# A change to a kernel

A Trainium2 kernel in raw Bass. Each change is traced through the code before it is run; then its result is given, and at the end why.

## The inputs

From the reference program:

~~~python
D_MODEL = 1024
BATCH = 1
SEQ = 512
DEPTH = 1
DEC_BATCH = 1
DEC_SEQ = 64
PAST_LEN = 512
CHUNK = 64
Q_BLOCK = 128
EPS = 1e-6
GLA_HEADS = 4
GLA_DK = 32
GLA_DV = 64
GLA_GATE_RANK = 16
GLA_TAU = 16.0
POOL_WINDOWS = (2, 4, 8, 16)
POOL_GROUP = 64
POOL_WIDTH = 256
POOL_HIST = 15
DIFF_HEADS = 4
DIFF_DH = 64
DIFF_DV = 128
MEM_LEN = 256
MEM_HEADS = 4
MEM_DH = 128
N_GROUPS = 4
EXPERTS_PER_GROUP = 4
N_EXPERTS = 16
TOP_K = 2
EXPERT_HIDDEN = 512
GLA_QK = GLA_HEADS * GLA_DK
GLA_V = GLA_HEADS * GLA_DV
DIFF_QK = DIFF_HEADS * 2 * DIFF_DH
DIFF_V = DIFF_HEADS * DIFF_DV
MIX_WIDTH = GLA_V + POOL_WIDTH + DIFF_V
IN_SIZES = (GLA_QK, GLA_QK, GLA_V, GLA_V, GLA_GATE_RANK, POOL_WIDTH, DIFF_QK, DIFF_QK, DIFF_V)
IN_WIDTH = 2 * GLA_QK + 2 * GLA_V + GLA_GATE_RANK + POOL_WIDTH + 2 * DIFF_QK + DIFF_V
kernel_name = 'hybrid_stream_encoder_step'
~~~

The reference program's inputs, by name, type and shape:

~~~text
x_prompt: float32 [1, 512, 1024]
x_sample: float32 [1, 64, 1024]
mem_prompt: float32 [1, 256, 1024]
cache_diff_k: float32 [1, 1, 512, 4, 128]
cache_diff_v: float32 [1, 1, 512, 4, 128]
cache_mem_k: float32 [1, 1, 256, 4, 128]
cache_mem_v: float32 [1, 1, 256, 4, 128]
state_gla: float32 [1, 1, 4, 32, 64]
state_pool: float32 [1, 1, 15, 256]
norm_mix_g: float32 [1, 1024]
w_in: float32 [1, 1024, 2576]
w_gla_a2: float32 [1, 16, 128]
b_gla_a: float32 [1, 128]
gla_norm_g: float32 [1, 64]
pool_w: float32 [1, 4, 64, 64]
pool_scale: float32 [1, 256]
lambda_q1: float32 [1, 64]
lambda_k1: float32 [1, 64]
lambda_q2: float32 [1, 64]
lambda_k2: float32 [1, 64]
diff_norm_g: float32 [1, 128]
w_out: float32 [1, 1024, 1024]
norm_mem_g: float32 [1, 1024]
mem_norm_g: float32 [1, 1024]
w_mem_q: float32 [1, 1024, 512]
w_mem_kv: float32 [1, 1024, 1024]
w_mem_o: float32 [1, 512, 1024]
norm_ffn_g: float32 [1, 1024]
w_router_group: float32 [1, 1024, 4]
b_router_group: float32 [1, 4]
w_router_expert: float32 [1, 1024, 16]
b_router_expert: float32 [1, 16]
w_exp_gate: float32 [1, 16, 1024, 512]
w_exp_up: float32 [1, 16, 1024, 512]
w_exp_down: float32 [1, 16, 512, 1024]
final_norm_g: float32 [1024]
~~~

## The kernel

This version passes the check below. Parts that the changes do not touch are left out, as marked.

~~~python
import math
from contextlib import ExitStack
import concourse.bass as bass
from concourse import mybir
F32 = mybir.dt.float32
F32R = mybir.dt.float32r
BF16 = mybir.dt.bfloat16
I32 = mybir.dt.int32
ALU = mybir.AluOpType
ACT = mybir.ActivationFunctionType
AX = mybir.AxisListType
P = 128
D = 1024
KB = D // P
SEQ, DEC, PAST, MEM = 512, 64, 512, 256
TOK = SEQ + DEC
TILES = 5
ROWS = [P, P, P, P, DEC]
# ... lines 19 to 27 left out
GROUPS, PER, E = 4, 4, 16
HID = 512
EXP_CLAMP = 40.0
UNIT = 4 * 512
# ... lines 32 to 35 left out
EMPTY = 2047
# ... lines 37 to 50 left out
    seen, out, bank = {"A": 0, "V": 0}, {}, 1
    for n, (key, who, *named) in enumerate(plan):
        place = named[0] if named else 1 - bank
        bank = place if place < 2 else bank
# ... lines 55 to 59 left out
def projection_plan():
    plan = [(("G", t), row_reader(t), (0, 1, 2, 3, 0)[t]) for t in range(TILES)]
# ... lines 62 to 67 left out
    for t in range(TILES):
        beside = [(("w_out", c, t - 1), "V", 1) for c in range(2)] if t else [(("memv", i), "A", 1) for i in range(2)]
        plan += beside[:1] + [(("diff_o", t), "V", 0)] + beside[1:] if t == TILES - 1 else beside + [(("diff_o", t), "V", 0)]
    plan += [(("w_out", c, TILES - 1), "V", 1 - c) for c in range(2)]
    plan += [(("mem_q", 0), "A")]
    for t in range(TILES):
        plan += [(("mem_q", t + 1), row_reader(t + 1))] if t + 1 < TILES else []
        plan += [(("w_mem_o", 0, t - 1), "V")] if t else []
        plan += [(("w_mem_o", 1, t - 1), "V")] if t == TILES - 1 else []
        plan += [(("mem_o", t), "V")]
        plan += [(("w_mem_o", 1, t - 1), "V")] if t and t < TILES - 1 else []
# ... lines 79 to 85 stand in the diff
def transpose_plan():
    plan = [(("G", t), "V", 0) for t in range(TILES)]
    plan += [(("R", g), "A", 1 - g) for g in range(2)]
    plan += [(("U", t), "A", 1) for t in range(TILES)]
    plan += [(("K", t), "A", 1) for t in range(TILES)]
    plan += [(("kend", g), "V", g) for g in range(2)]
# ... lines 92 to 110 left out
    plan = []
# ... lines 112 to 119 left out
    plan = [(("gate",), "V")] + [(("kv", g), "V") for g in range(3)]
# ... lines 121 to 128 left out
PJ, TR, SC = numbered(projection_plan()), numbered(transpose_plan()), numbered(score_plan())
# ... lines 130 to 134 left out
def layer_program(nc, A, O):
    ctx = ExitStack()
    with ctx:
        def sem(name):
            return ctx.enter_context(nc.semaphore(name))
# ... lines 140 to 144 left out
        h3_rows = nc.dram_tensor("h3_rows", (TOK, D), F32).ap()
# ... lines 146 to 148 left out
        def at(name, off, shape, dt=F32):
            return nc.alloc_sbuf_tensor_at(name, shape, dt, offset=off)
        def put(name, shape, dt=F32):
            size = math.prod(shape[1:]) * (2 if dt == BF16 else 4)
            off, place[0] = place[0], place[0] + (size + 31) // 32 * 32
            return at(name, off, shape, dt)
# ... lines 155 to 157 left out
        ident = put("ident", [P, P])
# ... lines 159 to 165 left out
        before = put("before", [P, P], BF16)
        onesb = put("onesb", [P, P], BF16)
        eidx = put("eidx", [P, E])
        tokid = put("tokid", [P, 2, TILES, 2], I32)
        chosen = put("chosen", [P, TILES, E], BF16)
# ... lines 171 to 179 stand in the diff
        small = put("small", [P, 2])
        tiny = put("tiny", [P, 48])
        extra_i = put("extra_i", [1, MAX_EXTRA + 1], I32)
        idx_extra = put("idx_extra", [P, 2], I32)
# ... lines 184 to 205 left out
        R_H = region(16384)
# ... lines 207 to 213 left out
        scratch = at("scratch", R_H, [P, 4096])
        R_MG, R_Q, R_K = region(9216), region(9216), region(9216)
# ... lines 216 to 228 left out
        R_MK, R_MV = region(4096), region(4096)
# ... lines 230 to 236 left out
        R_F = region(52480)
# ... lines 238 to 251 left out
        S = at("S", R_S, [P, 9, GH * GV])
# ... lines 253 to 286 left out
        wh = [at(f"wh{i}", off, [P, UNIT], F32R) for i, off in enumerate(
            (R_MG, R_ROW, R_RING + 6 * 4 * UNIT, R_RING + 7 * 4 * UNIT))]
        wl = [at(f"wl{i}", off, [P, UNIT], F32R) for i, off in enumerate((R_Q, R_K, R_MV, R_F))]
        xgh = at("xgh", R_F + 8192, [P, 2, KB, P], F32R)
        y = at("y", R_F + 16384, [P, 2, D])
        xg = at("xg", R_F + 24576, [P, 2, D])
        xgl = at("xgl", R_F + 32768, [P, 2, KB, P], F32R)
# ... lines 294 to 305 left out
        pj = [pb("pj0"), pb("pj1")]
        tr = [pb("tr_v"), pb("tr_a")]
        sc = ctx.enter_context(nc.psum_tensor("scores", [P, 4 * 512], F32))
# ... lines 309 to 315 left out
        hot5, m5, k5 = scratch[:, 840:940], scratch[:, 940:965], scratch[:, 965:990]
        r160 = scratch[:, 664:824]
        r20 = [scratch[:, 100 + 20 * i:120 + 20 * i].rearrange("p (t n) -> p t n", t=TILES) for i in range(6)]
        r5 = [scratch[:, 220 + 5 * i:225 + 5 * i] for i in range(7)]
        r80 = [scratch[:, 260 + 80 * i:340 + 80 * i].rearrange("p (t n) -> p t n", t=TILES) for i in range(4)]
        rank4 = scratch[:, 590:594]
# ... lines 322 to 333 stand in the diff
        px = [sc[:, 0:512], sc[:, 512:1024]]
        py = [sc[:, 1024:1536], sc[:, 1536:2048]]
# ... lines 336 to 362 left out
        pj_full, pj_act, pj_dve = sem("pj_full"), sem("pj_act"), sem("pj_dve")
# ... lines 364 to 366 left out
        dve_step, act_step, pool_step = sem("dve_step"), sem("act_step"), sem("pool_step")
# ... lines 368 to 380 left out
        hi_done, lo_done, pe_unit = sem("hi_done"), sem("lo_done"), sem("pe_unit")
        xt_done, xh_done, xl_done = sem("xt_done"), sem("xh_done"), sem("xl_done")
        sg_done, h_done, ht_done, hh_done, hl_done = (sem(n) for n in ("sg_done", "h_done", "ht_done", "hh_done", "hl_done"))
        y_done, out_ready, last_sum, last_ready = sem("y_done"), sem("out_ready"), sem("last_sum"), sem("last_ready")
        xg_in, y_out = ([sem(n + "0"), sem(n + "1")] for n in ("xg_in", "y_out"))
        acc_in = [sem(f"acc_in{t}") for t in range(TILES)]
        out_stored, last_in, last_out = sem("out_stored"), sem("last_in"), sem("last_out")
# ... lines 388 to 393 stand in the diff
        END_ORDER = list(range(TILES + 2))
        RS = {k: n for n, k in enumerate(
# ... lines 396 to 423 left out
        def pj_read(eng, key):
            read_out(eng, PJ, pj_act, pj_dve, key)
# ... lines 426 to 462 left out
        def _(sp):
            def unit(n):
                return A["dense"][n, :, 0:4 * DENSE[n][3]]
            def dense_load(n):
                if n >= DRING:
                    sp.wait_ge(pj_full, PJ[UNIT_USER[n - DRING]][0] + 1)
# ... lines 469 to 502 left out
            sp.wait_ge(pj_full, PJ[("Q", 1)][0] + 1)
# ... lines 504 to 521 left out
            def load(n_slot, free, name, e, part):
                free()
                src = A[name][part, e if isinstance(e, int) else bass.ds(e, 1)]
# ... lines 525 to 527 left out
            def step_load(e, j, last=False):
                name, who, part = step_unit(j, last)
                n = 6 * e + j + 2
                def free():
# ... lines 532 to 538 stand in the diff
                            tr_read(sp, ("x2", TILES - 1, g))
                    else:
                        sp.wait_ge(lo_done, n - (RING - 1))
                load(n % RING, free, name, e + who, part)
            def acc_store(t):
                pj_read(sp, ("w_mem_o", 1, t))
                sp.dma_start(acc_rows[P * t:P * t + ROWS[t], :], x_tile(t)).then_inc(acc_out, 16)
            for n in range(2):
                load(n, lambda: sp.wait_ge(pj_full, PJ[("mem_q", 4)][0] + 1), "w_exp_gate", 0, n)
            for e in range(E):
                for j in range(4 if e == E - 1 else 6):
# ... lines 550 to 552 left out
                    if e == 0 and j == 4:
                        for t in range(3, TILES):
                            acc_store(t)
                        sp.dma_start(gfin[:, :], A["final_norm_g"].unsqueeze(0).to_broadcast([P, D])).then_inc(gfin_in, 16)
# ... lines 557 to 563 left out
            sp.wait_ge(lo_done, NMOE - 6)
# ... lines 565 to 572 left out
            with sp.If(rounds > 0):
                sp.wait_ge(out_stored, 16 * TILES)
                with sp.Fori(0, rounds) as i:
                    e = sp.value_load(extra_i[0:1, bass.ds(i, 1)], min_val=0, max_val=E - 1)
                    for k in range(6):
                        name, part = ("w_exp_gate", "w_exp_up", "w_exp_down")[k // 2], k % 2
                        load(k, lambda: sp.wait_ge(lo_done, NMOE + 6 * i + (k - 5)), name, e, part)
# ... lines 580 to 588 left out
        def _(pool):
            steps = [0]
            def link(ins):
                steps[0] += 1
                ins.then_inc(pool_step, 1)
                pool.wait_ge(pool_step, steps[0])
# ... lines 595 to 608 left out
            ready(pool.affine_select(out=before[:, :], in_=before[:, :], compare_op=ALU.is_ge, fill=0.0, base=-1,
                                     pattern=[[1, P]], channel_multiplier=-1))
            ready(pool.memset(onesb[:, :], 1.0))
            ready(pool.memset(neghalf[:, :], -0.5))
            link(pool.memset(own[:, :], 0.0))
            for h in range(GH - 1):
                link(pool.memset(own[GK * h:GK * (h + 1), GV * h:GV * (h + 1)], 1.0))
# ... lines 616 to 624 stand in the diff
                link(pool.memset(hide_q[DH * m:DH * m + 1, 0:CH], 1.0))
            ready(pool.memset(hide_k[:, :], -1e30))
            link(pool.memset(keep, 1.0))
# ... lines 628 to 667 left out
            for g, win in enumerate((win_a, win_b, win_a, win_b)):
# ... lines 669 to 671 left out
                pool.tensor_tensor(ext[rows, b, 16:W], win[rows, b, 16:W], ext[rows, b, 16:W], ALU.subtract)\
# ... lines 673 to 677 left out
            for key in list(RS)[6 + TILES:RS[("end", END_COLS[0])]]:
                root(key)
# ... lines 680 to 688 stand in the diff
            def scatter(b, idx):
                pool.indirect_dma_start(acc_rows, bass.IndirectOffsetOnAxis(ap=idx, axis=0), y[:, b, :], None,
# ... lines 691 to 697 stand in the diff
            pool.wait_ge(acc_out, 16 * TILES)
            for e in range(E - 2):
                pool.wait_ge(xt_done, 2 * e + 2)
                gather(e % 2, idx_sb[:, e + 2:e + 3])
# ... lines 702 to 704 left out
                scatter(e % 2, idx_sb[:, e:e + 1])
            def sums(dst, e, landed):
                pool.indirect_dma_start(dst, None, acc_rows, bass.IndirectOffsetOnAxis(ap=idx_sb[:, e:e + 1], axis=0),
                                        bounds_check=TOK - 1, oob_is_err=False).then_inc(landed, 16)
            def out_scatter(rows, rows_idx, dec_idx):
                pool.indirect_dma_start(O[0][0], bass.IndirectOffsetOnAxis(ap=rows_idx, axis=0), rows, None,
                                        bounds_check=SEQ - 1, oob_is_err=False).then_inc(last_out, 16)
                pool.indirect_dma_start(O[1][0], bass.IndirectOffsetOnAxis(ap=dec_idx, axis=0), rows, None,
                                        bounds_check=DEC - 1, oob_is_err=False).then_inc(last_out, 16)
# ... lines 714 to 729 left out
            with pool.If(rounds > 0):
                pool.wait_ge(table_empty, 16)
                pool.wait_ge(slots_ready, 1)
                for i in range(2):
                    for t in range(TILES):
                        r = ROWS[t]
                        pool.indirect_dma_start(slots, bass.IndirectOffsetOnAxis(ap=slot_i[0:r, i, t:t + 1], axis=0),
                                                tokid[0:r, i, t, :], None, bounds_check=SLOT_ROWS - 1,
                                                oob_is_err=False).then_inc(table_out, 16)
# ... lines 739 to 744 left out
                with pool.Fori(0, rounds) as i:
                    pool.wait_ge(xt_done, 2 * E + 2 * i)
# ... lines 747 to 764 left out
        def _(act):
            steps = [0]
            def link(ins):
                steps[0] += 1
                ins.then_inc(act_step, 1)
                act.wait_ge(act_step, steps[0])
            def split_hi(e, b, j):
                n = 6 * e + j + 2
                s4 = n % WR
                act.wait_ge(moe_in[n % RING], 16 * (n // RING + 1))
                if not fixed(6 * e + j + 2 if isinstance(e, int) else e, WR):
                    act.wait_ge(pe_unit, 6 * e + (j - 1))
                act.activation(wh[s4][:, :], moe_raw[n % RING][:, :], ACT.Copy).then_inc(hi_done, 1)
# ... lines 778 to 794 left out
            def w_high(n):
                name, r, _, w = DENSE[n]
                slot = w_hi[:, n % DRING, 0:4 * w]
                if n in (MQ_UNIT, MQ_UNIT + 1):
                    act.wait_ge(mq_in[n - MQ_UNIT], 16 + 16 * (n - MQ_UNIT))
                    act.wait_ge(pj_full, PJ[UNIT_USER[n - DRING]][0] + 1)
# ... lines 801 to 818 left out
            def pj_out(key, dst, scale=None, at=None):
                act.wait_ge(pj_full, PJ[key][0] + 1)
# ... lines 821 to 946 left out
            for t in range(TILES):
                if t in (2, 3):
                    w_high(8 + t)
                if t < 4:
                    pj_out(("V", t), vrow[:, t, :], rs[:, 1, t:t + 1]).then_inc(pj_act, 1)
# ... lines 952 to 959 left out
            def pool_high(n):
                key, b = POOL_USES[n], POOL_USES[n][1]
                act.wait_ge(pj_full, PJ[key][0] + 1)
# ... lines 963 to 977 left out
            for t in range(TILES):
                j, r = PJ[("gla_o", t)][3], ROWS[t]
                act.wait_ge(pj_full, PJ[("gla_o", t)][0] + 1)
                if t:
                    act.wait_ge(ms_dve, t)
                act.activation(gla_sq[0:r, :], pj[j][0:r, 0:256], ACT.Square, scale=0.125).then_inc(sq_act, 1)
# ... lines 984 to 1008 left out
            def mixd_high(t):
                if t:
                    act.wait_ge(pj_full, PJ[("w_out", 1, t - 1)][0] + 1)
# ... lines 1012 to 1028 left out
            for s, (t, h) in enumerate(STEPS):
# ... lines 1030 to 1039 left out
                if h == HEADS - 1:
                    act.wait_ge(pj_full, PJ[("diff_o", t)][0] + 1)
# ... lines 1042 to 1050 left out
            act.wait_ge(pj_full, PJ[("diff_o", 4)][0] + 1)
# ... lines 1052 to 1088 left out
            def h3_out_of(t):
                act.wait_ge(h3_ready, t + 1)
                act.dma_start(h3_rows[P * t:P * t + ROWS[t], :], h3[0:ROWS[t], t % 2, :]).then_inc(h3_out[t % 2], 16)
# ... lines 1092 to 1097 left out
            act.dma_start(gffn[:, :], A["norm_ffn_g"].to_broadcast([P, D])).then_inc(gffn_in, 16)
            exps_m(0)
            for t in range(TILES):
                if t + 1 < TILES:
# ... lines 1102 to 1114 stand in the diff
                if t:
                    x2_square(t - 1)
            def logits_out(t):
# ... lines 1118 to 1122 left out
            logits_out(2)
            x2_out(TILES - 1)
            h3_out_of(TILES - 2)
# ... lines 1126 to 1132 stand in the diff
                act.activation(v, v, ACT.Exp).then_inc(route_exp, 1)
            act.activation(small[0:1, 1:2], neghalf[0:1, 0:1], ACT.Silu)
            def x_hi(e, b):
                for g in range(2):
                    act.wait_ge(xt_done, 2 * e + (g + 1))
                    if not fixed(e, 2):
                        act.wait_ge(pe_unit, 6 * e - 8)
                    act.activation(xgh[:, b, 4 * g:4 * g + 4, :], px[g].rearrange("p (k q) -> p k q", k=4),
                                   ACT.Copy).then_inc(xh_done, 1)
            def silu(e, bank, units):
                act.wait_ge(pe_unit, units)
# ... lines 1144 to 1146 left out
            def hid_hi(e, b, units=None):
                act.wait_ge(ht_done, e + 1)
                if not fixed(e, 2):
                    act.wait_ge(pe_unit, 6 * e - 4)
                act.activation(hTh[:, b, :, :], ph[:, :].rearrange("p (k q) -> p k q", k=4), ACT.Copy)\
                    .then_inc(hh_done, 1)
            def y_evac(g, b, c, units, stores):
                act.wait_ge(pe_unit, units)
# ... lines 1155 to 1160 left out
            def step(e, b, last=False):
                first = fixed(e, 1)
# ... lines 1163 to 1173 left out
                if not first:
                    y_evac(gsl[:, e - 1:e], 1 - b, 1, 6 * e + 2, None)
                for j in range(3, 9):
# ... lines 1177 to 1186 stand in the diff
                end_square(t)
            act.wait_ge(next_sum, 1)
# ... lines 1189 to 1193 left out
            with act.If(rounds > 0):
                y_evac(1.0, 1, 0, NMOE - 1, 8 * E - 16)
                y_evac(1.0, 1, 1, NMOE, None)
                with act.Fori(0, rounds) as i:
                    r, units = i + E, 6 * i + NMOE
                    act.wait_ge(pe_unit, units)
                    x_hi(r, 0)
                    for k in range(6):
# ... lines 1202 to 1204 left out
                        if k >= WR:
                            act.wait_ge(pe_unit, units + (k - 3))
                        act.activation(wh[k % WR][:, :], moe_raw[k][:, :], ACT.Copy).then_inc(hi_done, 1)
# ... lines 1208 to 1217 left out
        def _(dve):
            steps = [0]
            def link(ins):
                steps[0] += 1
                ins.then_inc(dve_step, 1)
                dve.wait_ge(dve_step, steps[0])
            def tt(out, a, b, op):
                return dve.tensor_tensor(out, a, b, op)
            def tr_wait(key):
                dve.wait_ge(tr_full, TR[key][0] + 1)
            def split_lo(e, b, j):
                n = 6 * e + j + 2
                s4 = n % WR
                dve.wait_ge(hi_done, n + 1)
                tt(wl[s4][:, :], moe_raw[n % RING][:, :], wh[s4][:, :].bitcast(F32), ALU.subtract).then_inc(lo_done, 1)
            def low_T(key, dst, hi, n, r=P):
# ... lines 1234 to 1236 left out
                tt(dst, src, hi.bitcast(F32), ALU.subtract).then_inc(tr_dve, 1)
            def w_low(n, ks=range(4)):
# ... lines 1239 to 1243 left out
                if name in GAIN_OF:
                    for k in ks:
                        dve.wait_ge(w_hi_done, 4 * n + k + 1)
                        dve.scalar_tensor_tensor(out=w_lo[:, n % DRING, w * k:w * k + w], in0=srcs[k],
                                                 scalar=gains[:, GAIN_OF[name], r // P + k:r // P + k + 1],
                                                 in1=w_hi[:, n % DRING, w * k:w * k + w].bitcast(F32),
                                                 op0=ALU.mult, op1=ALU.subtract).then_inc(w_lo_done, 1)
                else:
                    dve.wait_ge(w_hi_done, 4 * n + 4)
                    tt(w_lo[:, n % DRING, 0:4 * w], raw[:, n % DRING, 0:4 * w], w_hi[:, n % DRING, 0:4 * w].bitcast(F32),
                       ALU.subtract).then_inc(w_lo_done, 4)
# ... lines 1255 to 1260 left out
            def x_half_low(t, g, n):
                ks = slice(4 * g, 4 * g + 4)
                dve.wait_ge(xT_hi_done, n)
                tt(xT_lo[:, t, ks, :], xT_raw[:, t, ks, :], xT_hi[:, t, ks, :].bitcast(F32), ALU.subtract).then_inc(xT_lo_done, 1)
            def x_low(t):
                dve.wait_ge(xT_hi_done, t + 4)
                if t < 4:
                    dst, src, hi = xT_lo[:, t], xT_raw[:, t], xT_hi[:, t]
                else:
                    dst, src, hi = xT_pack[:, :, DEC:P], xsT_raw, xT_pack[:, :, 0:DEC]
                tt(dst[:, :, :], src[:, :, :], hi[:, :, :].bitcast(F32), ALU.subtract).then_inc(xT_lo_done, 1)
            def fold(key, scale, *parts):
                j = PJ[key][3]
                dve.wait_ge(pj_full, PJ[key][0] + 1)
                for i, (dst, cs) in enumerate(parts):
# ... lines 1276 to 1280 left out
                    else:
                        ins.then_inc(pj_dve, 1)
# ... lines 1283 to 1410 left out
            def head_norm(key, width, dst, gain_bc, ready, free_key):
# ... lines 1412 to 1419 left out
                dve.wait_ge(pj_dve, PJ[free_key][2] + 1)
# ... lines 1421 to 1434 left out
            def pool_low(h):
                key, b = POOL_USES[h], POOL_USES[h][1]
                dst, hi = ((plT_lo[:, b, :], plT_hi[:, b, :]), (plT_pack[:, b, DEC:P], plT_pack[:, b, 0:DEC]))[h % 2]
                dve.wait_ge(high_done, HIGH[key] + 1)
                dve.scalar_tensor_tensor(out=dst, in0=pj_of(key)[:, 0:(SEQ, DEC)[h % 2]], scalar=pscale[:, b:b + 1],
                                         in1=hi.bitcast(F32), op0=ALU.mult, op1=ALU.subtract).then_inc(pj_dve, 1)
# ... lines 1441 to 1496 left out
            def add_rows(name, c, t, dst, src):
                j, r, h = PJ[(name, c, t)][3], ROWS[t], slice(512 * c, 512 * c + 512)
                dve.wait_ge(pj_full, PJ[(name, c, t)][0] + 1)
                if t < 4:
                    tt(dst[:, t, h], pj[j][:, :], src[:, t, h], ALU.add).then_inc(pj_dve, 1)
                else:
                    link(tt(dst[0:r, t, h], pj[j][0:r, :], src[0:r, t, h], ALU.add))
                    tt(dst[0:r, t, h], pj[j][r:P, :], dst[0:r, t, h], ALU.add).then_inc(pj_dve, 1)
# ... lines 1505 to 1547 left out
            def mem_o_low(t):
# ... lines 1549 to 1552 left out
                tt(dst, src, omT_hi[:, t % 2, :, 0:r].bitcast(F32), ALU.subtract).then_inc(pj_dve, 1)
            def logits(t):
                r, j = ROWS[t], PJ[("router", t)][3]
                dve.wait_ge(pj_full, PJ[("router", t)][0] + 1)
                dve.wait_ge(rs_ready, RS[("x2", t)] + 1)
                dve.scalar_tensor_tensor(out=lg[0:r, t, :], in0=pj[j][0:r, 0:20], scalar=rs[0:r, 3, t:t + 1],
                                         in1=br[0:r, :], op0=ALU.mult, op1=ALU.add).then_inc(pj_dve, 1)
# ... lines 1560 to 1584 left out
            for t in range(TILES):
                r = ROWS[t]
                sc_read(dve, ("mem", t))
# ... lines 1588 to 1593 stand in the diff
                if t + 1 == TILES - 1:
                    dve.wait_ge(tr_full, TR[("mq", 2)][0] + 1)
                    dve.wait_ge(rs_ready, RS[("x1", 4)] + 1)
                    fold(("mem_q", 4), rs[0:DEC, 2, 4:5], (rowbuf[0:DEC, 0, :], slice(0, 512)))
                if t:
                    add_rows("w_mem_o", 0, t - 1, X, xw)
# ... lines 1600 to 1606 stand in the diff
                    x1_T(t + 2)
                if t + 1 < TILES:
                    max_m(t + 1)
# ... lines 1610 to 1631 left out
            dve.wait_ge(pj_dve, PJ[("router", 4)][2] + 1)
            def bc(ap, n):
                return ap.unsqueeze(len(ap.shape)).to_broadcast(list(ap.shape) + [n])
            first = eidx[:, 0:4]
# ... lines 1636 to 1654 left out
            tt(hot1, all5[:, :, 1:5, :], bc(group, 4), ALU.mult)
            first_best(by_group(r80[0]), r20[3], r20[4], hot2, rank_g)
            link(tt(hot2, hot2, bc(group, 4), ALU.mult))
            tt(chosen[:, :, :], r80[1], r80[2], ALU.add).then_inc(chosen_ready, 1)
            for i in range(2):
# ... lines 1660 to 1672 stand in the diff
            dve.wait_ge(pj_full, PJ[("entries",)][0] + 1)
            parts = pj[PJ[("entries",)][3]][:, 0:2 * E].rearrange("p (c e) -> p c e", c=2)
            link(dve.tensor_scalar(listed, parts[:, 0], -64.0, float(EMPTY), ALU.mult, ALU.add))
            tt(idx_sb[:, :], listed, parts[:, 1], ALU.subtract).then_inc(pj_dve, 1)
            link(tt(r20[3], r20[3], group, ALU.mult))
            dve.tensor_reduce(r5[3], r20[3], AX.X, ALU.add).then_inc(route_arg, 1)
            link(dve.tensor_copy(posc, pj[PJ[("pos",)][3]][:, 0:96]))
            pos, cnt = posc[:, 0:80].rearrange("p (t e) -> p t e", e=E), posc[:, 80:96]
# ... lines 1681 to 1688 left out
            link(dve.tensor_copy(gpart[:, 0], gate[:, :, :]))
            link(tt(grest, gate[:, :, :], gpart[:, 0], ALU.subtract))
# ... lines 1691 to 1697 stand in the diff
                       bc(gpart[:, :, i, :].rearrange("p c t -> p t c"), E), ALU.mult)
                    ins = tt(gheld[:, i, :, 3, :], r80[i + 1], chosen[:, :, E - 1:E].to_broadcast([P, TILES, E]), ALU.mult)
                ins.then_inc(gheld_ready, 1)
                dve.tensor_copy(tokid[:, :, :, 1].bitcast(F32), gate[:, :, :])
            def gates_out():
                dve.wait_ge(pj_full, PJ[("gates",)][0] + 1)
                parts = py[0][:, 0:4 * E].rearrange("p (c e) -> p c e", c=4)
                link(dve.tensor_copy(gsl[:, :], parts[:, 0]))
                link(tt(gsl[:, :], gsl[:, :], parts[:, 1], ALU.add))
                link(dve.tensor_copy(idx_f[:, 0:1], parts[:, 3, E - 2:E - 1]))
                tt(gsl[:, :], gsl[:, :], parts[:, 2], ALU.add).then_inc(pj_dve, 1)
# ... lines 1709 to 1716 left out
            def extra_lists(part):
                if part == 0:
                    dve.wait_ge(pj_dve, PJ[("gates",)][2] + 1)
# ... lines 1720 to 1725 left out
                if part == 2:
# ... lines 1727 to 1729 left out
                    dve.tensor_copy(last_tok[:, :], idx_sb[:, E - 1:E].to_broadcast([P, P])).then_inc(last_tok_ready, 1)
# ... lines 1731 to 1752 left out
            def x_lo(e, b):
                for g in range(2):
                    dve.wait_ge(xh_done, 2 * e + (g + 1))
                    tt(xgl[:, b, 4 * g:4 * g + 4, :], px[g].rearrange("p (k q) -> p k q", k=4),
                       xgh[:, b, 4 * g:4 * g + 4, :].bitcast(F32), ALU.subtract).then_inc(xl_done, 1)
            def hidden(e, units):
                dve.wait_ge(sg_done, e + 1)
                dve.wait_ge(pe_unit, units)
# ... lines 1761 to 1767 left out
            def hid_lo(e, b):
                dve.wait_ge(hh_done, e + 1)
                tt(hTl[:, b, :, :], ph[:, :].rearrange("p (k q) -> p k q", k=4),
                   hTh[:, b, :, :].bitcast(F32), ALU.subtract).then_inc(hl_done, 1)
            def step(e, b, last=False):
# ... lines 1773 to 1781 left out
                for j in range(3, 9):
# ... lines 1783 to 1786 left out
                    if e == E - 2 and j == 6:
                        dve.wait_ge(last_tok_T, 1)
                        dve.tensor_scalar(shared[:, :], px[0][:, 0:P], next_tok, None, ALU.is_equal).then_inc(shared_ready, 1)
# ... lines 1790 to 1805 left out
            def last_add(c):
                h = slice(512 * c, 512 * c + 512)
                dve.wait_ge(pe_unit, NMOE - 1 + c)
# ... lines 1809 to 1819 stand in the diff
            for t in range(1, TILES):
                out_tile("end", t)
# ... lines 1822 to 1827 left out
            with dve.If(rounds > 0):
                with dve.Fori(0, rounds) as i:
                    r, units = i + E, 6 * i + NMOE
                    x_lo(r, 0)
                    for k in range(6):
# ... lines 1833 to 1835 left out
                        tt(wl[k % WR][:, :], moe_raw[k][:, :], wh[k % WR][:, :].bitcast(F32), ALU.subtract)\
                            .then_inc(lo_done, 1)
# ... lines 1838 to 1841 left out
        def _(pe):
# ... lines 1843 to 1847 left out
            def mm(out, lhsT, rhs, start, stop):
                return pe.matmul(out, lhsT, rhs, start=start, stop=stop, skip_group_check=True)
# ... lines 1850 to 1856 left out
            def project(key, t, hi, lo, units, w, part=None):
# ... lines 1858 to 1869 left out
                if part != 0:
                    ins.then_inc(pj_full, 1)
# ... lines 1872 to 1900 left out
            def gate_logits():
# ... lines 1902 to 1905 left out
                mm(half(("gate",))[:, 512:TOK], wa2[:, :], gaT[:, 512:TOK], True, True).then_inc(sc_full, 1)
# ... lines 1907 to 1946 left out
            def gla_out(t):
# ... lines 1948 to 1956 left out
                ins.then_inc(pj_full, 1)
# ... lines 1958 to 1966 left out
            def pool_map(n):
# ... lines 1968 to 1971 left out
                mm(pj_of(POOL_USES[n])[:, 0:w], poolw[:, b, :], ext[:, b, c0:c0 + w], True, True).then_inc(pj_full, 1)
# ... lines 1973 to 2042 left out
            for s, (t, h) in enumerate(STEPS):
# ... lines 2044 to 2067 left out
                if h == HEADS - 1:
                    ins.then_inc(pj_full, 1)
# ... lines 2070 to 2085 left out
            def mem_q(t):
                for g in range(2):
                    tr_read(pe, ("x1", t, g))
                hi, lo = (lambda k: x1T_hi[:, t % 2, k, :]), (lambda k: x1T_lo[:, t % 2, k, :])
# ... lines 2090 to 2102 left out
            def w_mem_o(c, t):
                hi, lo = (lambda k: omT_hi[:, t % 2, k, :]), (lambda k: omT_lo[:, t % 2, k, :])
                pj_read(pe, ("mem_o", t))
                project(("w_mem_o", c, t), t, hi, lo if t < 4 else None, (MO_UNIT + c,), 512)
            def router(t):
# ... lines 2108 to 2112 left out
                ins.then_inc(pj_full, 1)
# ... lines 2114 to 2120 left out
            for t in range(TILES):
# ... lines 2122 to 2143 left out
                ins.then_inc(pj_full, 1)
# ... lines 2145 to 2164 left out
            def logits_T(t):
                j = claim("pj", PJ, PJ_KEYS, ("router", t), pj_act, pj_dve)
                sc_read(pe, ("lt", t))
                pe.transpose(pj[j][0:ROWS[t], 0:20], lgT[:, t - 2, 0:ROWS[t]], ident[0:20, 0:20]).then_inc(pj_full, 1)
            def keep_warm(n):
                pe.wait_ge(hi_done, 1)
                for _ in range(n):
                    mm(py[1], wh[0][:, 0:P], wh[0][:, 0:512], True, True)
# ... lines 2173 to 2180 left out
            keep_warm(17)
            pe.wait_ge(chosen_ready, 1)
            j = claim("pj", PJ, PJ_KEYS, ("pos",), pj_act, pj_dve)
            mm(pj[j][:, 0:96], onesb[:, :], hide_q[:, CH:CH + 32].unsqueeze(1).to_broadcast([P, 3, 32]), True, False)
            for i in range(TILES):
                r = ROWS[i]
                mm(pj[j][:, E * i:E * i + E], before[0:r, :], chosen[0:r, i, :], False, False)
# ... lines 2188 to 2203 stand in the diff
                    for t in range(TILES):
                        r = ROWS[t]
                        ins = mm(py[0][:, 0:4 * E], placed[0:r, i, t, :], gheld[0:r, i, t].rearrange("p v e -> p (v e)"),
                                 i == 0 and t == 0, i == 1 and t == TILES - 1)
                ins.then_inc(pj_full, 1)
            def x_turn(e, buf, landed):
                pe.wait_ge(xg_in[buf], landed)
                for g in range(2):
                    if not fixed(e, 1):
                        pe.wait_ge(xl_done, 2 * e + (g - 1))
                    for k in range(4):
                        ins = pe.transpose(px[g][:, P * k:P * k + P], xg[:, buf, P * (4 * g + k):P * (4 * g + k) + P],
                                           ident[:, :])
                    ins.then_inc(xt_done, 1)
# ... lines 2218 to 2221 left out
            def split_mm(out, hi, lo, slot, start, stop):
# ... lines 2223 to 2227 left out
                ins.then_inc(pe_unit, 1)
            def gate_or_up(bank, buf, part, slot, split):
                pe.wait_ge(lo_done, split)
                split_mm(bank[:, :], xgh[:, buf, 4 * part:4 * part + 4, :], xgl[:, buf, 4 * part:4 * part + 4, :], slot,
                         part == 0, part == 1)
# ... lines 2233 to 2239 left out
            def down(e, c, buf, slot, split):
# ... lines 2241 to 2244 left out
                pe.wait_ge(lo_done, split)
                split_mm(py[c], hTh[:, buf, :, :], hTl[:, buf, :, :], slot, not is_step(e, E - 1), True)
            def step(e, b, last=False):
                s4 = lambda j: (2 + 6 * b + j) % WR
                first = fixed(e, 1)
                if not last:
                    x_turn(e + 1, 1 - b, 8 * e + (16 if b == 0 else 24))
                if not first:
# ... lines 2253 to 2258 stand in the diff
                        pe.wait_ge(last_tok_ready, 1)
                        pe.transpose(px[0][:, 0:P], last_tok[:, :], ident[:, :]).then_inc(last_tok_T, 1)
                    if not first:
                        pe.wait_ge(sg_done, e)
                    for part in range(2):
                        gate_or_up(pg[1 - b], 1 - b, part, s4(2 + part), 6 * e + (5 + part))
# ... lines 2265 to 2270 left out
                if first:
                    pj_read(pe, ("gates",))
# ... lines 2273 to 2284 stand in the diff
                for b in range(2):
                    step(2 * i + b, b)
# ... lines 2287 to 2345 left out
    arrays, ins, laid = {}, {}, laid_out(_np, inputs)
# ... lines 2347 to 2349 left out
        ins[name] = nc.dram_tensor(f"in_{name}", a.shape, mybir.dt.from_np(a.dtype), kind="ExternalInput").ap()
# ... lines 2351 to 2354 left out
~~~

## The check

Each version is built for the chip and then run in the instruction-level simulator with its race detector on. The run must end, and the outputs must be finite and agree with the reference within bounds. A version can fail by a data race, a semaphore race, a deadlock, NaN or inf, wrong values, a read of memory that it has not written, or a refusal by the build. The simulator fills memory that was never written with NaN and refuses most reads of bytes that still belong to an earlier tile.

## Change 1, to the kernel above

~~~diff
--- before.py
+++ after.py
@@ -79,7 +79,7 @@
         plan += [(("router", t - 3), "V")] if t >= 3 else []
     plan += [(("w_mem_o", c, TILES - 1), "V") for c in range(2)]
     plan += [(("router", t), "V") for t in range(2, TILES)]
-    plan += [(("pos",), "V"), (("entries",), "V"), (("gates",), "V")]
+    plan += [(("pos",), "V"), (("first",), "V", 3), (("entries",), "V"), (("gates",), "V")]
     return plan
 def key_blocks(t):
     return t + 1 if t < 4 else 5
@@ -171,9 +171,12 @@
         empty = put("empty", [P, 2 * SLOT_ROWS // P], I32)
         gate = put("gate", [P, 2, TILES])
         slot_i = put("slot_i", [P, 2, TILES], I32)
-        lane = put("lane", [P, P])
+        lane = put("lane", [P, P + 1])
         entry = put("entry", [P, TILES, 2])
         idx_sb = put("idx_sb", [P, E], I32)
+        idx_first = put("idx_first", [P, 2], I32)
+        first_base = put("first_base", [P, 2])
+        twice = put("twice", [P, TILES, 2], BF16)
         idx_dec = put("idx_dec", [P, 1], I32)
         idx_next = put("idx_next", [P, 2], I32)
         gsl = put("gsl", [P, E])
@@ -322,12 +325,14 @@
         more, upto, base, ones16 = (scratch[:, 600 + 16 * i:616 + 16 * i] for i in range(4))
         r8x16 = scratch[0:1, 680:680 + MAX_EXTRA * E].rearrange("p (i e) -> p i e", e=E)
         placed = at("placed", R_H + 4096, [P, 2, TILES, P], BF16)
+        placed_first = at("placed_first", R_H + 7936, [P, TILES, P], BF16)
         held = at("held", R_H + 9728, [P, 2, TILES, 2, E], BF16)
         gheld = at("gheld", R_H + 6656, [P, 2, TILES, 4, E], BF16)
         gpart = at("gpart", R_H + 11328, [P, 3, 2, TILES], BF16)
         grest = scratch[:, 2810:2820].rearrange("p (i t) -> p i t", i=2)
         idx_f = scratch[:, 2996:3001]
         listed = scratch[:, 2760:2760 + E]
+        key_first, listed_first = scratch[:, 2780:2780 + TILES], scratch[:, 2790:2792]
         posc, posi = scratch[:, 2640:2736], [scratch[:, 2740 + 5 * i:2745 + 5 * i] for i in range(2)]
         extra_f = scratch[0:1, 820:820 + MAX_EXTRA]
         pg, pu, ph = pj, tr[0], tr[1]
@@ -388,6 +393,7 @@
         next_in, next_sum, next_ready = sem("next_in"), sem("next_sum"), sem("next_ready")
         last_tok_ready, last_tok_T, shared_ready = sem("last_tok_ready"), sem("last_tok_T"), sem("shared_ready")
         acc_again, out_again = sem("acc_again"), sem("out_again")
+        half_in = sem("half_in")
         y_all, xg_clear, place_ready, gheld_ready = sem("y_all"), sem("xg_clear"), sem("place_ready"), sem("gheld_ready")
         END_COLS = [(0, 1), (1, 3), (3, TILES), (TILES, TILES + 1), (TILES + 1, TILES + 2)]
         AGAIN_COLS = [(0, 3), (3, TILES)]
@@ -532,7 +538,7 @@
                     if n < 6:
                         sp.wait_ge(pj_full, PJ[("mem_q", 4) if n < 4 else ("w_mem_o", 1, 4)][0] + 1)
                     elif n < RING:
-                        sp.wait_ge(xg_in[0], 16)
+                        sp.wait_ge(half_in, 16)
                         sp.wait_ge(acc_out, 16 * TILES)
                         sp.wait_ge(h3_ready, TILES)
                         for g in range(2):
@@ -616,9 +622,12 @@
             ready(pool.memset(own[GK * 3:P, GV * 3:], 1.0))
             ready(pool.iota(eidx[:, :], [[1, E]], base=0, channel_multiplier=0, allow_small_or_imprecise_dtypes=True))
             ready(pool.iota(tokid[:, :, :, 0], [[0, 2], [P, TILES]], base=0, channel_multiplier=1))
-            link(pool.iota(lane[:, :], [[1, P]], base=0, channel_multiplier=0, allow_small_or_imprecise_dtypes=True))
+            link(pool.iota(lane[:, :], [[1, P + 1]], base=0, channel_multiplier=0, allow_small_or_imprecise_dtypes=True))
             link(pool.iota(entry[:, :, 0], [[-2, TILES]], base=30, channel_multiplier=0, allow_small_or_imprecise_dtypes=True))
             link(pool.iota(entry[:, :, 1], [[0, TILES]], base=127, channel_multiplier=-1, allow_small_or_imprecise_dtypes=True))
+            link(pool.tensor_scalar(twice[:, :, :], entry[:, :, :], 2.0, None, ALU.mult))
+            for c in range(2):
+                link(pool.memset(first_base[:, c:c + 1], 2.0 * EMPTY + c))
             ready(pool.memset(empty[:, :], EMPTY))
             link(pool.memset(hide_q[:, :], 0.0))
             for m in range(2):
@@ -680,9 +689,15 @@
             pj_read(pool, ("w_mem_o", 1, TILES - 1))
             pool.memset(xg[:, :, :], 0.0).then_inc(xg_clear, 1)
             pool.wait_ge(xg_clear, 1)
-            pj_read(pool, ("entries",))
             pool.wait_ge(h3_out[0], 16 * 3)
             pool.wait_ge(h3_out[1], 16 * 2)
+            pj_read(pool, ("first",))
+            halves = h3_rows.rearrange("t (c d) -> (t c) d", c=2)
+            for c in range(2):
+                pool.indirect_dma_start(xg[:, 0, 512 * c:512 * c + 512], None, halves,
+                                        bass.IndirectOffsetOnAxis(ap=idx_first[:, c:c + 1], axis=0), bounds_check=2 * TOK - 1,
+                                        oob_is_err=False).then_inc((xg_in[0], half_in)[c], 16)
+            pj_read(pool, ("entries",))
             def gather(b, idx):
                 pool.indirect_dma_start(xg[:, b, :], None, h3_rows, bass.IndirectOffsetOnAxis(ap=idx, axis=0),
                                         bounds_check=TOK - 1, oob_is_err=False).then_inc(xg_in[b], 16)
@@ -691,7 +706,6 @@
                                         bounds_check=TOK - 1, oob_is_err=False, compute_op=ALU.add).then_inc(y_out[b], 16)
             def mark(n):
                 return pool.tensor_tensor(pool_mark[:, n:n + 1], neghalf[0:1, 0:1], neghalf[0:1, 1:2], ALU.add)
-            gather(0, idx_sb[:, 0:1])
             gather(1, idx_sb[:, 1:2])
             pool.memset(xs[:, :], 0.0).then_inc(xg_clear, 1)
             pool.wait_ge(xg_clear, 2)
@@ -1102,13 +1116,15 @@
                     mq_out(t + 1)
                 tr_out(("pm", t, 0), pmT[:, t % 2, 0:4, 0:ROWS[t]], heads_view(tr[1], 4, ROWS[t]))
                 if t == TILES - 1:
-                    split_hi(0, 0, -2)
+                    split_hi(0, 0, -1)
                 act.wait_ge(pj_full, PJ[("mem_o", t)][0] + 1)
                 high(("mem_o", t), omT_hi[:, t % 2, :, 0:ROWS[t]], heads_view(pj[PJ[("mem_o", t)][3]], 4, ROWS[t]))
                 if t + 2 < TILES:
                     x1_high(t + 2)
                 if t + 1 < TILES:
                     exps_m(t + 1)
+                if t == TILES - 2:
+                    split_hi(0, 0, -2)
                 if t >= 2:
                     h3_out_of(t - 2)
                     x2_out(t - 2)
@@ -1126,7 +1142,7 @@
             logits_out(3)
             logits_out(4)
             h3_out_of(TILES - 1)
-            for j in (-1, 0, 1):
+            for j in range(2):
                 split_hi(0, 0, j)
             for i, v in enumerate((r20[1], r5[3])):
                 act.wait_ge(route_arg, i + 1)
@@ -1177,10 +1193,11 @@
                     if j == 6:
                         hid_hi(e, b)
                     split_hi(e, b, j)
+                if first:
+                    pj_read(act, ("gates",))
                 y_evac(gsl[:, e:e + 1], b, 0, 6 * e + 7, 8 * e - 8 * b)
             x_hi(0, 0)
             split_hi(0, 0, 2)
-            pj_read(act, ("gates",))
             for e in range(E):
                 step(e, e % 2, last=e == E - 1)
             for t in range(3, TILES):
@@ -1588,6 +1605,8 @@
                 link(dve.reciprocal(nrec[0:r, t % 2, :], psumm[0:r, t % 2, :]))
                 tt(probm[0:r, t % 2, :, :], probm[0:r, t % 2, :, :],
                    nrec[0:r, t % 2, :].unsqueeze(2).to_broadcast([r, MH, MEM]), ALU.mult).then_inc(pm_ready, 1)
+                if t == TILES - 1:
+                    split_lo(0, 0, -2)
                 tr_wait(("pm", t, 1))
                 dve.tensor_copy(pmT[:, t % 2, 4:8, 0:r], tr[0][:, :].rearrange("p (h q) -> p h q", h=4)[:, :, 0:r])\
                     .then_inc(tr_dve, 1)
@@ -1600,7 +1619,7 @@
                 if t + 1 < TILES:
                     q_T(t + 1)
                 else:
-                    split_lo(0, 0, -2)
+                    split_lo(0, 0, -1)
                     add_rows("w_mem_o", 1, t - 1, X, xw)
                 mem_o_low(t)
                 if t + 2 < TILES:
@@ -1660,13 +1679,22 @@
                 ins = tt(held[:, i], r80[i + 1].unsqueeze(2).to_broadcast([P, TILES, 2, E]), bc(entry[:, :, :], E), ALU.mult)
             link(ins)
             dve.wait_ge(pj_full, PJ[("pos",)][0] + 1)
+            pos_first = pj[PJ[("pos",)][3]][:, 0:80].rearrange("p (t e) -> p t e", e=E)[:, :, 0]
+            link(dve.scalar_tensor_tensor(out=key_first, in0=pos_first, scalar=1.0, in1=chosen[:, :, 0], op0=ALU.add,
+                                          op1=ALU.mult))
+            tt(placed_first[:, :, :], lane[:, 1:P + 1].unsqueeze(1).to_broadcast([P, TILES, P]), bc(key_first, P), ALU.is_equal)\
+                .then_inc(place_ready, 1)
             both = scratch[:, 340:500].rearrange("p (i n) -> p i n", i=2)
             at_pos = pj[PJ[("pos",)][3]][:, 0:80].unsqueeze(1).to_broadcast([P, 2, 80])
             tt(r160.rearrange("p (i n) -> p i n", i=2), both, at_pos, ALU.mult).then_inc(pj_dve, 1)
+            dve.wait_ge(pj_full, PJ[("first",)][0] + 1)
+            link(dve.scalar_tensor_tensor(out=listed_first, in0=px[1][:, 0:1].to_broadcast([P, 2]), scalar=-64.0,
+                                          in1=first_base[:, :], op0=ALU.mult, op1=ALU.add))
+            tt(idx_first[:, :], listed_first, px[1][:, 1:2].to_broadcast([P, 2]), ALU.subtract).then_inc(pj_dve, 1)
             dve.wait_ge(pj_dve, PJ[("pos",)][2] + 1)
             link(dve.tensor_reduce(scratch[:, 2740:2750], r160.rearrange("p (n e) -> p n e", e=E), AX.X, ALU.add))
             for i in range(2):
-                tt(placed[:, i], lane[:, :].unsqueeze(1).to_broadcast([P, TILES, P]), bc(posi[i], P), ALU.is_equal)\
+                tt(placed[:, i], lane[:, 0:P].unsqueeze(1).to_broadcast([P, TILES, P]), bc(posi[i], P), ALU.is_equal)\
                     .then_inc(place_ready, 1)
             tt(r20[1], lg[:, :, 0:4], bc(group_max, 4), ALU.subtract).then_inc(route_arg, 1)
             link(tt(r20[3], r20[3], best, ALU.subtract))
@@ -1691,7 +1719,6 @@
             link(dve.tensor_copy(gpart[:, 1], grest))
             link(tt(grest, grest, gpart[:, 1], ALU.subtract))
             link(dve.tensor_copy(gpart[:, 2], grest))
-            split_lo(0, 0, -1)
             def gates_held():
                 for i in range(2):
                     tt(gheld[:, i, :, 0:3, :], r80[i + 1].unsqueeze(2).to_broadcast([P, TILES, 3, E]),
@@ -1809,11 +1836,11 @@
                 dve.wait_ge(last_in, 16)
                 tt(xs[:, h], xs[:, h], py[c], ALU.add).then_inc(last_sum, 1)
             x_lo(0, 0)
-            gates_held()
             for j in range(3):
                 split_lo(0, 0, j)
-                if j == 1:
-                    gates_out()
+                if j == 0:
+                    gates_held()
+            gates_out()
             dve.wait_ge(gfin_in, 16)
             for e in range(E):
                 step(e, e % 2, last=e == E - 1)
@@ -2188,16 +2215,22 @@
                 ins = mm(pj[j][:, E * i + E:96], onesb[0:r, :],
                          chosen[0:r, i, :].unsqueeze(1).to_broadcast([r, TILES - i, E]), False, i == TILES - 1)
             ins.then_inc(pj_full, 1)
-            keep_warm(6)
+            keep_warm(3)
+            pe.wait_ge(place_ready, 1)
+            for t in range(TILES):
+                r = ROWS[t]
+                ins = mm(px[1][:, 0:2], placed_first[0:r, t, :], twice[0:r, t, :], t == 0, t == TILES - 1)
+            ins.then_inc(pj_full, 1)
+            keep_warm(9)
             j = claim("pj", PJ, PJ_KEYS, ("entries",), pj_act, pj_dve)
             for i in range(2):
-                pe.wait_ge(place_ready, i + 1)
+                pe.wait_ge(place_ready, i + 2)
                 for t in range(TILES):
                     r = ROWS[t]
                     ins = mm(pj[j][:, 0:2 * E], placed[0:r, i, t, :], held[0:r, i, t].rearrange("p v e -> p (v e)"),
                              i == 0 and t == 0, i == 1 and t == TILES - 1)
             ins.then_inc(pj_full, 1)
-            keep_warm(22)
+            keep_warm(8)
             def gates():
                 pe.wait_ge(gheld_ready, 1)
                 for i in range(2):
@@ -2253,6 +2286,8 @@
                     pe.wait_ge(h_done, e)
                 for part in range(2):
                     gate_or_up(pu, b, part, s4(part), 6 * e + (3 + part))
+                    if first and part == 0:
+                        gates()
                 if not last:
                     pe.wait_ge(xl_done, 2 * e + 4)
                     if is_step(e, E - 2):
@@ -2273,12 +2308,26 @@
                 for c in range(2):
                     j = (2 if last else 4) + c
                     down(e, c, b, s4(j), 6 * e + (3 + j))
-            x_turn(0, 0, 16)
+            def half_turn(g):
+                pe.wait_ge((xg_in[0], half_in)[g], 16)
+                for k in range(4):
+                    ins = pe.transpose(px[g][:, P * k:P * k + P], xg[:, 0, P * (4 * g + k):P * (4 * g + k) + P], ident[:, :])
+                ins.then_inc(xt_done, 1)
+            half_turn(0)
             pj_read(pe, ("entries",))
             for part in range(2):
+                pe.wait_ge(xh_done, part + 1)
+                pe.wait_ge(lo_done, part + 1)
+                for k in range(4):
+                    w, hi = slice(512 * k, 512 * k + 512), xgh[:, 0, 4 * part + k, :]
+                    mm(pg[0][:, :], hi, wh[part][:, w], part == 0 and k == 0, False)
+                    mm(pg[0][:, :], hi, wl[part][:, w], False, False)
+                if part == 0:
+                    half_turn(1)
                 pe.wait_ge(xl_done, part + 1)
-                gate_or_up(pg[0], 0, part, part, part + 1)
-            gates()
+                for k in range(4):
+                    ins = mm(pg[0][:, :], xgl[:, 0, 4 * part + k, :], wh[part][:, 512 * k:512 * k + 512], False, part == 1 and k == 3)
+                ins.then_inc(pe_unit, 1)
             for e in range(2):
                 step(e, e)
             with pe.Fori(1, E // 2 - 1) as i:
~~~

### Trace

1. Hunks in order.
- Projection plan: key ("first",) at place 3 between pos and entries.
- SBUF: `lane` to P+1 columns; new `idx_first`, `first_base`, `twice`.
- Scratch: new `placed_first` at R_H+7936, `key_first`, `listed_first`.
- New semaphore `half_in`; SP waits on it instead of `xg_in[0]`.
- Pool setup: iota of 129 columns, `twice`, `first_base`.
- Pool gather for expert 0: two half-row gathers into `xg[:, 0]`, incrementing `xg_in[0]` and `half_in`; the old gather is removed.
- ACT: `split_hi(0,0,-2)` moves to t=3, `-1` to t=4; the late loop keeps 0 and 1; the gates read moves into step 0.
- DVE: `split_lo` of -2 and -1 move to t=4; `placed_first` and `idx_first` are added; `gates_held` and `gates_out` move later.
- PE: a matmul into px[1], changed warm-up counts, `half_turn`, expert 0's gate split into high and low parts, `gates()` inside step 0.

2. Plan arithmetic. `bank = place if place < 2 else bank` leaves the alternation alone for place 3. From `w_out 1` at place 0: mem_q0→1, mem_q1→0, mem_o0→1. t=1: mem_q2→0, w0→1, mem_o1→0, w1→1. t=2 is the same. t=3: mem_q4→0, w0→1, mem_o3→0, w1→1, router0→0. t=4: w(0,3)→1, w(1,3)→0, mem_o4→1, router1→0. Then w(0,4)→1, w(1,4)→0, routers 2,3,4→1,0,1, pos→0, first→3, entries→1, gates→0. The PE increments pj_full in the order pos, first, entries, gates, and DVE increments pj_dve in the same order. Counts agree. Pos sits in pj[0].

3. Scratch bytes relative to R_H: placed 4096–6656, gheld 6656–7936, placed_first 7936–9216 (5·128·2 = 1280), held 9728–10368, posc 10560–10944, listed 11040–11104, key_first 11120–11140, listed_first 11160–11168, grest 11240–11280, gpart from 11328. The printed neighbours do not overlap. The `put` growth is 4·32 = 128 bytes, small.

4. Are the first-list values right? key = (pos+1)·chosen, compared with lanes 1..128, so an unchosen token has key 0 and matches none. `twice` holds 60−4t and 254−2p, integers below 256 and so exact in bf16. The index is 4094+c−64(60−4t)−(254−2p) = 256t+2p+c, which is row 2·token+c of `halves`. An empty place gives 4094 or 4095, above 2·TOK−1 = 1151, and is skipped into the zeroed `xg`. Closed by that arithmetic. Each DVE instruction there has at most one PSUM tensor input, which the Trainium skill's PSUM page allows.

5. Are `twice` and `first_base` ready? Both are linked before `ready(pool.memset(empty...` and `ready(... hide_k ...)` on Pool. The body of `ready` and the waits on it are left out; nothing printed is against it.

6. px[1] reuse. DVE reads px[1] for `idx_first` and increments pj_dve. Pool waits `pj_read(pool, ("first",))` before the half gathers, and `half_turn(1)` waits `half_in` ≥ 16 before writing px[1]. Ordered. half_turn(0) writes px[0], for which the new matmul has no use.

7. Gathers. `xg_in[0]` still reaches 16 for expert 0, so `x_turn(2)` at 8·1+24 = 32 keeps its count. `half_in` has one increment and SP and PE wait for 16. Gather 1 goes to `xg[:, 1]`. No semaphore is met by a foreign increment here.

8. lo_done and deadlock. ACT issues -2 at t=3 and -1 at t=4; DVE's `split_lo` waits hi_done 1 and 2. lo_done is then 2 before routing begins. In step 0, `split_lo(0,0,0)` gives lo_done 3, up part 0 runs, then `gates()` needs gheld_ready, which DVE gives just after that split_lo. `gates_out` waits for the gates on DVE after splits 1 and 2; split_hi of 2 needs pe_unit 1, which PE gives before `gates()`. x_lo's second half needs xh_done 2, from half_turn(1), issued after the high part 0. No cycle. ACT and PE read ("gates",) before the y evacuation and the downs, and the downs reuse py[0] only after that.

9. The new gate code writes pg[0]. `pg, pu, ph = pj, tr[0], tr[1]`, so pg[0] is pj[0], the bank of pos by step 2. Who still reads pos? Besides the r160 product, DVE has, after entries:
`tt(idx_sb[:, :], listed, parts[:, 1], ALU.subtract).then_inc(pj_dve, 1)`
`link(tt(r20[3], r20[3], group, ALU.mult))`
`dve.tensor_reduce(r5[3], ...).then_inc(route_arg, 1)`
`link(dve.tensor_copy(posc, pj[PJ[("pos",)][3]][:, 0:96]))`.
The last is a read of pj[0] after the entries increment. It increments dve_step alone, which DVE itself waits on.

10. What held PE back before? The old code had `pe.wait_ge(xl_done, part + 1)` ahead of `gate_or_up(pg[0], ...)`. xl_done comes from `x_lo(0, 0)`, later than the posc copy in DVE's program and behind its link wait, so the copy was complete. The new code issues `mm(pg[0][:, :], hi, wh[part][:, w], part == 0 and k == 0, False)` first and waits xl_done only afterwards.

11. Do the remaining waits cover the copy? The waits ahead of that first matmul are xg_in[0] ≥ 16, pj_read entries, xh_done ≥ 1 and lo_done ≥ 1.
- Entries: incremented by idx_sb, three instructions before the copy.
- lo_done 1: given at t=4 by step 8, long before the copy.
- xg_in[0]: Pool, which waited only for first, h3_out and the clear.
- xh_done 1: ACT's x_hi after xt_done 1. Before it ACT waits `route_arg` 1 and 2; the second is the reduce just before the copy. Completion of the reduce says nothing about the instruction after it.
- xt_done 1: PE's own half_turn(0), behind xg_in[0].
None passes through the posc copy or anything later on DVE. So the write of pj[0] with start and the DVE read of pj[0] columns 0..96 are unordered.

12. Would timing usually save it? ACT does an Exp, a Silu and two half-tile steps after route_arg 2, and keep_warm(8) delays PE, so the copy likely ends first in practice. Timing is no order. The Trainium skill's page on PSUM says a TensorE write and a VectorE read on one bank and quadrant must be guarded by semaphore, and that the chip raises a collision when the two overlap.

13. Remaining places: the earlier writes of wh[0] (R_MG) and wh[1] (R_ROW), with wl[0] and wl[1] over R_Q and R_K, meet unseen tenants whose lines are left out. rowbuf's transposes precede the pm transposes of t=4 in PE order, which ACT has awaited in tr_out before -1. No finding there.

14. Weighing: values, counts and progress hold. The fault is the moved xl_done wait, which alone separated the posc read of pj[0] from the first gate matmul into pg[0]. The pair is unordered on every schedule, so the forecast is a data race report at the first high-part gate matmul of expert 0.

Verdict before the run: it fails with a data race (chance of passing: 12 in 100).

### Result

The version failed with a data race.

~~~text
PsumBankConflict: PSUM bank conflict (core 0): PE WRITE(pj0) and the earlier DVE READ(pj0) both use PSUM bank 0, partitions 0-31, and nothing orders them: the earlier instruction is DVE instruction #467 and engine PE is only synchronized with DVE instructions through #466.
Prior Instruction I-3502 : DVE TensorCopy out=[dt.float32@scratch_101_set+2640:[[4096, 128], [1, 96]]] in=[dt.float32@pj0_set:[[512, 128], [1, 96]]]  update:S[dve_step]++1
Current Instruction I-6458 :  PE Matmult wait:S[lo_done]>=1 out=[dt.float32@pj0_set:[[512, 128], [1, 512]]] in=[dt.float32r@wh0_165_set:[[2048, 128], [1, 512]], dt.float32r@xgh_173_set:[[2048, 128], [1, 128]]] start_tensor_calc=True stop_tensor_calc=False tile_size=(128, 128) tile_position=(0, 0) 
~~~

## Trying a fix

Steps 9 to 11 found this: I-3502, DVE #467, is the `posc` copy, and I-6458 is the first gate matmul into `pg[0]`, synchronized only through #466. Moving the copy ahead of the entries increment makes `pj_read(pe, ("entries",))` cover it and keeps the early matmuls.

~~~diff
--- before.py
+++ after.py
@@ -1702,8 +1702,8 @@
             parts = pj[PJ[("entries",)][3]][:, 0:2 * E].rearrange("p (c e) -> p c e", c=2)
             link(dve.tensor_scalar(listed, parts[:, 0], -64.0, float(EMPTY), ALU.mult, ALU.add))
+            link(dve.tensor_copy(posc, pj[PJ[("pos",)][3]][:, 0:96]))
             tt(idx_sb[:, :], listed, parts[:, 1], ALU.subtract).then_inc(pj_dve, 1)
             link(tt(r20[3], r20[3], group, ALU.mult))
             dve.tensor_reduce(r5[3], r20[3], AX.X, ALU.add).then_inc(route_arg, 1)
-            link(dve.tensor_copy(posc, pj[PJ[("pos",)][3]][:, 0:96]))
             pos, cnt = posc[:, 0:80].rearrange("p (t e) -> p t e", e=E), posc[:, 80:96]
             dve.wait_ge(route_exp, 1)
~~~

The copy's link wait completes before `idx_sb` is issued, and PE waits for that increment before the gate matmul. The copy stays behind the entries wait and writes columns 2640 to 2736, clear of `listed` at 2760; no semaphore count changes. `r5[3]` is now followed by the left-out lines without a link wait between, which is a small risk. The larger one is a later fault in the reordered gates or weight splits that this stop hid. Chance of passing: 77 in 100.

The patched version passed the check.

The run confirms that the copy's new place closes the conflict, and it shows none of the later faults that the forecast feared; the patched version was not run on a chip. The patch cures the fault. The `idx_sb` release now waits for the `posc` copy. The copy could likely also stand just before DVE's entries wait, if its scratch columns are free by then.

## Why change 1 failed

The Trainium skill's PSUM page gives the deciding rule: a TensorE write and a VectorE read of one bank and quadrant need a semaphore between them. Before the change, `pe.wait_ge(xl_done, part + 1)` ahead of `gate_or_up(pg[0], ...)` gave it. A chip would be harmed whenever the two overlap: `PSUM_COLLISION` and, mostly, wrong reads. If the matmul wrote first, the copy would read gate sums in place of the positions. How often either would happen on a chip was not measured.

The trace in hindsight. Steps 9 to 11 decided it: the bank alias, the late posc read, and the chain ending at the reduce. The message confirms the first two and fits the third.

Step 12 is false in "an Exp, a Silu and two half-tile steps": only the g=0 half of `x_hi` precedes the first gate matmul, since g=1 waits `xt_done` ≥ 2, which `half_turn(1)` gives later. That does not touch the finding, and its "likely ends first in practice" is a guess.

Step 13 rests on left-out lines, as does the body of `ready` in step 5. The pass of the patched version shows no fault in the simulator at those places, nor in steps 3, 4, 6, 7 and 8. Two small slips do not touch the finding: in step 1, `split_lo(0, 0, -2)` already stood at t=4 and only moves earlier within it, and in step 11 Pool had also waited `pj_read(pool, ("w_mem_o", 1, TILES - 1))`, which is far older than the copy.

To carry over. When a wait is moved behind the first matmuls of a PSUM accumulation, list every earlier access to that bank by another engine, under all the bank's names, and check that the remaining waits cover the last access of each engine, not merely the instruction before it.
